# A change to a kernel

A Trainium2 kernel in raw Bass. Each change is traced through the code before it is run; then its result is given, and at the end why.

## The inputs

From the reference program:

~~~python
D_MODEL = 1024
BATCH = 1
SEQ = 1024
DEPTH = 1
N_MLA_HEADS = 4
MLA_NOPE_DIM = 64
MLA_ROPE_DIM = 32
MLA_QK_DIM = MLA_NOPE_DIM + MLA_ROPE_DIM
MLA_V_DIM = 64
MLA_Q_RANK = 384
MLA_KV_RANK = 256
MLA_WIDTH = N_MLA_HEADS * MLA_V_DIM
N_FOX_HEADS = 4
FOX_HEAD_DIM = 64
FOX_WIDTH = N_FOX_HEADS * FOX_HEAD_DIM
FOX_FORGET_BIAS_INIT = 3.0
S5_GROUPS = 16
S5_GROUP_CH = 16
S5_STATE = 64
S5_WIDTH = S5_GROUPS * S5_GROUP_CH
N_BRANCHES = 3
BRANCH_WIDTH = 256
D_FF = 2816
CONV_WIDTH = 3
Q_BLOCK = 128
ROPE_THETA = 10000.0
NORM_EPS = 1e-6
NEG_INF = -1e30
IN_WIDTHS = (MLA_Q_RANK, MLA_KV_RANK, MLA_ROPE_DIM,
             FOX_WIDTH, FOX_WIDTH, FOX_WIDTH, N_FOX_HEADS,
             S5_WIDTH, N_BRANCHES * D_MODEL)
D_IN = sum(IN_WIDTHS)
kernel_name = "hybrid_mla_fox_s5_gated_trunk"
~~~

The reference program's inputs, by name, type and shape:

~~~text
x: float32 [1, 1024, 1024]
positions: int32 [1, 1024]
attn_norm_g: float32 [1, 1024]
w_in: float32 [1, 1024, 4772]
q_lat_norm_g: float32 [1, 384]
w_uq: float32 [1, 384, 4, 96]
kv_lat_norm_g: float32 [1, 256]
w_ukv: float32 [1, 256, 4, 128]
mla_q_norm_g: float32 [1, 96]
mla_k_norm_g: float32 [1, 96]
fox_q_norm_g: float32 [1, 64]
fox_k_norm_g: float32 [1, 64]
fox_f_bias: float32 [1, 4]
s5_lambda_re: float32 [1, 16, 64]
s5_lambda_im: float32 [1, 16, 64]
s5_b_re: float32 [1, 16, 64, 16]
s5_b_im: float32 [1, 16, 64, 16]
s5_c_re: float32 [1, 16, 16, 64]
s5_c_im: float32 [1, 16, 16, 64]
s5_d: float32 [1, 16, 16]
s5_log_step: float32 [1, 16]
s5_w_glu: float32 [1, 256, 256]
s5_b_glu: float32 [1, 256]
w_branch: float32 [1, 3, 256, 1024]
w_out: float32 [1, 1024, 1024]
ffn_norm_g: float32 [1, 1024]
w_up: float32 [1, 1024, 5632]
ffn_conv_w: float32 [1, 3, 5632]
w_down: float32 [1, 2816, 1024]
~~~

## The kernel

This version passes the check below. Parts that the changes do not touch are left out, as marked.

~~~python
from contextlib import ExitStack
import math
import numpy as np
import concourse.bass as bass
from concourse import mybir
F32 = mybir.dt.float32
F32R = mybir.dt.float32r
BF16 = mybir.dt.bfloat16
I32 = mybir.dt.int32
ALU = mybir.AluOpType
ACT = mybir.ActivationFunctionType
AX = mybir.AxisListType
P = 128
T, D, KD = 1024, 1024, 8
TT = T // P
BANK = 512
Q_RANK, KV_RANK = 384, 256
H, NOPE, ROPE = 4, 64, 32
QK = NOPE + ROPE
VD = 64
FH, FD = 4, 64
GR, GC, ST = 16, 16, 64
# ... lines 23 to 27 left out
KR = FD + 2 * FH + 2
# ... lines 29 to 32 left out
C_U = C_F + FH
# ... lines 34 to 52 left out
        self.gpsimd, self.sync, self.done, self.glu_scalar = gpsimd, sync, done, glu_scalar
# ... lines 54 to 61 left out
def setup(nc, ctx, ins):
# ... lines 63 to 86 left out
    m.ident = m.sb("ident", [P, P])
# ... lines 88 to 98 left out
    m.ps = ctx.enter_context(nc.psum_tensor("ps", [P, 8, BANK], F32))
    m.h_hi = cols(m.R, 0, KD, T)
    m.h_lo = cols(m.R, KD * T, KD, T)
    m.dve_step, m.pool_step = (Chain(ctx.enter_context(nc.semaphore(n))) for n in ("dve_step", "pool_step"))
# ... lines 103 to 105 left out
    m.scr_act = nc.dram_tensor("scr_act", (FF // P, P, T), F32, kind="Internal").ap()
    m.scr_lat = nc.dram_tensor("scr_lat", (P, TT * 672), F32, kind="Internal").ap()
    return m
def f32(ap):
    return ap.bitcast(F32)
class NormAndTurn:
    def __init__(self, m, tag, gain, squares_to, scaled_to):
        self.m, self.gain, self.squares_to, self.scaled_to = m, gain, squares_to, scaled_to
        self.rows = cols(m.F, 0, TT, D)
        self.sq_done, self.ms_done, self.rstd_done, self.scaled, self.turned, self.hi_done, self.done = (
            m.sem(f"{tag}_{n}") for n in ("sq", "ms", "rstd", "scaled", "turned", "hi", "lo"))
        self.ssq, self.rstd, self.expo = m.stat[:, 0:TT], m.stat[:, 8:8 + TT], m.stat[:, 16:16 + TT]
    def square(self, act, i):
        self.m.nc.scalar.activation(self.squares_to(i), self.rows[:, i, :], ACT.Square,
                                    accum_out=self.ssq[:, i:i + 1]).then_inc(self.sq_done, 1)
        act.wait_ge(self.sq_done, i + 1)
    def mean(self, dve, i):
        dve.wait_ge(self.sq_done, i + 1)
        self.m.nc.vector.tensor_scalar(self.ssq[:, i:i + 1], self.ssq[:, i:i + 1], 1.0 / D, EPS, ALU.mult, ALU.add).then_inc(self.ms_done, 1)
# ... lines 125 to 131 left out
    def scale(self, dve, i):
        dve.wait_ge(self.rstd_done, i + 1)
        self.m.nc.vector.tensor_scalar(self.scaled_to[:, i, :], self.rows[:, i, :], self.rstd[:, i:i + 1], None, ALU.mult).then_inc(self.scaled, 1)
    def keep_busy(self, n):
# ... lines 136 to 172 stand in the diff
    vec_in, row_in, vec_turned, vec_done, const = (m.sem(n) for n in ("vec_in", "row_in", "vec_turned", "vec_done", "const"))
    nrm = NormAndTurn(m, "attn", m.g_attn, lambda i: cols(m.R, 31744, D), cols(m.F, 0, TT, D))
    x_in = [m.sem(f"x_in{i}") for i in range(TT)]
    chunks = [(0, 420), (C_U, GR * GC)]
    PAIR = (420, 932)
    NW, PW, UW = 420, BANK, GR * GC
    ROW = 448
    HALF = KD // 2
# ... lines 181 to 184 left out
    RAW_AT = (13600, 15648, 11552)
    raw = [cols(m.F, at, HALF, NW) for at in RAW_AT[:2]]
    raw_u = [cols(m.F, at, HALF, UW) for at in RAW_AT[:2]]
    quarter = [cols(m.F, at, HALF, PW) for at in RAW_AT]
    W0 = 2 * KD * T
    S_AT = (W0, W0 + 2 * HALF * BANK)
    B_AT = (S_AT[1] + 2 * HALF * BANK, S_AT[1] + 2 * HALF * BANK + 2 * HALF * PW)
    s_hi, s_lo = ([cols(m.R, at + e * HALF * BANK, HALF, BANK) for at in S_AT] for e in range(2))
    s_sum = [cols(m.plain_in_r(f"pair_sum{i}", at + HALF * BANK, HALF * BANK), 0, HALF, BANK) for i, at in enumerate(S_AT)]
    spare = cols(m.F, 17696, 2, BANK)
    lat_junk = m.vecs[:, P:3 * P].bitcast(BF16)
    b_hi, b_lo = ([cols(m.R, at + e * HALF * PW, HALF, PW) for at in B_AT] for e in range(2))
# ... lines 197 to 203 stand in the diff
    lat_ssq, lat_expo, lat_rstd = m.stat[:, 24:40], m.stat[:, 40:56], m.statb[:, 0:2 * TT]
# ... lines 205 to 214 stand in the diff
        return a[:, HALF * inner:HALF * inner + HALF, BANK * tokens:BANK * tokens + BANK]
    PAIR_A = {1: [part(a, 0, 0) for a in (m.h_hi, m.h_lo)], 2: [part(a, 0, 1) for a in (m.h_hi, m.h_lo)],
              4: [part(a, 1, 1) for a in (m.h_hi, m.h_lo)]}
# ... lines 218 to 221 left out
    def b_split(n):
        return FIRST_SPLITS + n + 1
    def mm_of(j, t=3):
        return 4 * JOBS.index(j) + t + 1
# ... lines 226 to 239 left out
    def copied(n):
        return sum(len(pieces(i // TT, i % TT)) for i in range(n % 2, n + 1, 2))
# ... lines 242 to 254 left out
    scaled = m.fox_scaled = m.sem("fox_scaled")
    m.fox_bias = m.sem("fox_bias")
    m.fox_gain = [m.colv[:, 155 + i:156 + i] for i in range(2)]
# ... lines 258 to 267 stand in the diff
            sp.dma_start(m.scr_lat[:, cut], m.lat[:, 4 * half:4 * half + 4, :].rearrange("p a b -> p (a b)")).then_inc(m.lat_out, 16)
# ... lines 269 to 281 stand in the diff
            n = v.shape[1]
            sp.dma_start(m.rowg[:, at:at + n], v[0].partition_broadcast(P)).then_inc(row_in, 16)
            at += n
        for i, v in enumerate((m.ins["fox_q_norm_g"], m.ins["fox_k_norm_g"])):
# ... lines 286 to 292 stand in the diff
        load_quarter(1, 1, 2)
        sp.wait_ge(w_lo_done, b_split(1))
        load_quarter(0, 1, 1)
# ... lines 296 to 305 stand in the diff
        m.gate_fill.load(sp)
        sp.wait_ge(out_act, copied(tiles - 2))
        sp.wait_ge(out_dve, copied(tiles - 1))
        sp.dma_start(m.scr_u.rearrange("(t p) c -> p t c", p=P), m.u).then_inc(m.u_out, 16)
    def fox_power(pool, n):
        t = FOX_ORDER[n]
        at = slice(t * ndim, (t + 1) * ndim)
        pool.wait_ge(ms_done, n + 1)
        nc.gpsimd.tensor_tensor(rstd[:, at], ssq[:, at], flat(half_power)[:, 0:ndim], ALU.pow).then_inc(rstd_done, 1)
    def gpsimd(pool):
        m.pool_step.on(pool)
        m.pool_step(nc.gpsimd.memset(m.ident[:], 0.0))
# ... lines 318 to 347 left out
    def tensor(pe):
# ... lines 349 to 351 left out
        for j in range(CONV):
            nc.tensor.transpose(m.ps[:, 5, j * P:j * P + 44], m.vecs[0:44, j * P:(j + 1) * P], m.ident[0:44, 0:44])
        nc.tensor.transpose(m.ps[:, 5, 3 * P:3 * P + 67], m.vecs[0:67, 0:P], m.ident[0:67, 0:67]).then_inc(vec_turned, 1)
        def product(c, t, k, bank):
            width = chunks[c][1]
            hi, lo = (a[:, k, t * P:(t + 1) * P] for a in (m.h_hi, m.h_lo))
            wh, wl = w_hi[c % 2][:, k, 0:width], w_lo[c % 2][:, k, 0:width]
            o = m.ps[:, bank, 0:width]
            nc.tensor.matmul(o, hi, wh, start=(k == 0), stop=False)
            nc.tensor.matmul(o, hi, wl, start=False, stop=False)
            mm = nc.tensor.matmul(o, lo, wh, start=False, stop=(k == KD - 1))
# ... lines 363 to 385 stand in the diff
                pe.wait_ge(sum_lo, SUM_LO[j])
            hi, lo = PAIR_A[j]
            wh, wl = b_hi[1 - n % 2], b_lo[1 - n % 2]
            for t in range(4):
                if j == 2:
                    pe.wait_ge(out_act if t % 2 == 0 else out_dve, copied(4 + t))
# ... lines 392 to 395 left out
                o, cut, opens = m.ps[:, PAIR_BANK[j] + t, 0:PW], slice(t * P, (t + 1) * P), j in (1, 2, 7, 3)
                for k in range(HALF):
# ... lines 398 to 400 left out
                mm.then_inc(pair_mm, 1)
        for t in range(TT):
# ... lines 403 to 405 left out
            else:
                pe.wait_ge(out_act if n % 2 == 0 else out_dve, copied(n - 4))
            for k in range(KD):
                if t == 0 and k % HALF == 0:
                    pe.wait_ge(w_lo_done, b_split(6) + 1 + k // HALF)
# ... lines 411 to 416 left out
        pe.wait_ge(out_act, copied(LAST + 4))
        pe.wait_ge(out_dve, copied(LAST + 5))
    def scalar(act):
# ... lines 420 to 422 left out
        at = 44
        for v in (m.ins["attn_norm_g"], m.ins["ffn_norm_g"], m.ins["q_lat_norm_g"], m.ins["kv_lat_norm_g"], m.ins["s5_b_glu"]):
# ... lines 425 to 442 stand in the diff
                act.wait_ge(pair_mm, mm_of(JOBS[n - 2]))
            nc.scalar.activation(b_hi[1 - n % 2], quarter[RAW_OF[n]], ACT.Copy).then_inc(w_hi_done, 1)
        def sum_high(z, made, after, parts):
            act.wait_ge(sums_made, made)
            act.wait_ge(*after)
            for to, src in parts:
                nc.scalar.activation(to, src, ACT.Copy).then_inc(sum_hi, 1)
        def copy_block(j, tokens, half):
            for t in range(4):
                act.wait_ge(pair_mm, mm_of(j, t))
                for to, first, width in pair_pieces(half, 4 * tokens + t):
                    nc.scalar.activation(to, m.ps[:, PAIR_BANK[j] + t, first:first + width], ACT.Copy).then_inc(pair_copied, 1)
                yield
# ... lines 456 to 462 stand in the diff
            for i, (a, b) in enumerate(lat_parts):
# ... lines 464 to 468 left out
        def fox_square(n):
            t = FOX_ORDER[n]
            act.wait_ge(pair_added, adds((t // 4, 1), t % 4))
# ... lines 472 to 499 stand in the diff
            next(p1), next(p1), next(p1)
# ... lines 501 to 510 left out
            sum_high(0, 3, (pair_mm, mm_of(7)), ((s_hi[0][:, 0:2], spare),))
# ... lines 512 to 517 left out
            sum_high(1, 5, (pair_mm, mm_of(6)), ((s_hi[1], s_sum[1]),))
            p5 = copy_block(5, 0, 1)
            for t in range(4):
# ... lines 521 to 527 stand in the diff
            act.wait_ge(z_done, 1)
# ... lines 529 to 535 stand in the diff
                    nc.scalar.activation(to, m.ps[:, 4 + n % 4, first:first + width], ACT.Copy).then_inc(out_act, 1)
# ... lines 537 to 540 left out
            if n == TT - 1:
                pair()
    def vector(dve):
        step = m.dve_step.on(dve)
        V = nc.vector
# ... lines 546 to 583 left out
        def fox_scale(n):
            t = FOX_ORDER[n]
            dve.wait_ge(rstd_done, n + 1)
            if n == 0:
# ... lines 588 to 598 stand in the diff
        def b_sum(n, to, x, y, op):
            if n:
                dve.wait_ge(b_sums, n)
# ... lines 602 to 608 stand in the diff
                ins = V.tensor_tensor(to, to, a21[1][:, cut], ALU.subtract)
# ... lines 610 to 619 left out
        def third_sum(cut, to):
            step(V.tensor_tensor(to, a21[0][:, cut], a22[0][:, cut], ALU.add))
            step(V.tensor_tensor(to, to, a21[1][:, cut], ALU.add))
            V.tensor_tensor(to, to, a22[1][:, cut], ALU.add).then_inc(sums_made, 1)
        def fourth_sum():
            z = s_sum[1]
            dve.wait_ge(pair_mm, mm_of(6))
# ... lines 627 to 633 left out
        def add_block(j, tokens, half, t, after):
            dve.wait_ge(pair_mm, mm_of(j, t))
            dve.wait_ge(pair_copied, copies(after, t))
            for to, first, width in pair_pieces(half, 4 * tokens + t):
                V.tensor_tensor(to, m.ps[:, PAIR_BANK[j] + t, first:first + width], to, ALU.add).then_inc(pair_added, 1)
# ... lines 639 to 650 left out
        def pair():
            low, high, whole = slice(0, 2), slice(2, 4), slice(0, 4)
# ... lines 653 to 660 left out
            sum_low(1, 3, whole, s_sum[1])
# ... lines 662 to 668 stand in the diff
            lat_scales(0)
            split_b(4)
            dve.wait_ge(pair_mm, mm_of(7))
# ... lines 672 to 677 left out
            sum_low(1, 6, whole, s_sum[1])
# ... lines 679 to 685 stand in the diff
            lat_scales(1)
# ... lines 687 to 693 left out
            forget_logs()
# ... lines 695 to 741 stand in the diff
            if n in SUMS_AT:
# ... lines 743 to 747 left out
            if n % 2 == 1:
                dve.wait_ge(prod, n + 1)
                for to, first, width in pieces(n // TT, n % TT):
                    nc.vector.tensor_copy(to, m.ps[:, 4 + n % 4, first:first + width]).then_inc(out_dve, 1)
            if n == TT - 1:
                pair()
            if n == LAST + 5:
# ... lines 755 to 761 stand in the diff
        self.m = m
        self.banks = [banks[i % len(banks)] for units, banks in plan for i in range(2 * units)]
        self.count = len(self.banks) // 2
        at = 2 * KD * T
        self.raw, self.stage = cols(m.F, 17920, KD, P), cols(m.F, 17408, BANK)
        at += 12 * T
        self.w_hi = [cols(m.R, at + 2 * i * T, KD, P) for i in range(2)]
        self.w_lo = [cols(m.R, at + (2 * i + 1) * T, KD, P) for i in range(2)]
        self.w_in, self.hi, self.lo, self.half_mm, self.out, self.stored = (
            m.lasting_sem(f"gate_{n}") for n in ("w_in", "hi", "lo", "mm", "out", "stored"))
        self.at = {"pe": 0, "act": 0}
        self.copied = self.split = self.loaded = self.saved = 0
        self.w_src = m.ins["w_in"][0].rearrange("(k p) n -> p k n", p=P)
    def load(self, sp):
        u, self.loaded = self.loaded, self.loaded + 1
        if u < self.count:
# ... lines 778 to 780 left out
            sp.dma_start(self.raw, self.w_src[:, :, C_G + n * D + d * P:C_G + n * D + (d + 1) * P]).then_inc(self.w_in, 16)
# ... lines 782 to 793 left out
    def tensor(self, pe, n):
        m, nc = self.m, self.m.nc
        for i in range(self.at["pe"], self.at["pe"] + n):
# ... lines 797 to 805 left out
            src = (m.h_hi, m.h_lo, m.h_hi)[which]
# ... lines 807 to 865 left out
    hi = slice(VD * (h % 2), VD * (h % 2) + VD)
    lo = slice(VD - VD * (h % 2), 2 * VD - VD * (h % 2))
    return vv[h][:, :, hi], vv[h][:, :, lo]
class Attention:
    def __init__(self, m, tag, kd, q_of, k_of, vv, q_t, k_t, p_buf, pt, osum, branch, ready, fill, table, gain=None, v_ready=None, numbers=None, rows_ready=None, later=None):
        self.m, self.kd, self.q_of, self.k_of, self.vv, self.q_t, self.k_t = m, kd, q_of, k_of, vv, q_t, k_t
        self.p_buf, self.pt, self.osum, self.branch, self.ready, self.fill = p_buf, pt, osum, branch, ready, fill
        self.opening, self.table, self.gain, self.v_ready = OPENING[branch], table, gain, v_ready
# ... lines 874 to 881 left out
        self.S = [m.ps[:, 2 * i:2 * i + 2, :].rearrange("p b n -> p (b n)") for i in range(2)]
        fills = [(w, 0, 0) for w in "qk"]
# ... lines 884 to 886 left out
        self.fills = fills
        self.upto = {f[:2]: n + 1 for n, f in enumerate(fills)}
        self.at = {f: n for n, f in enumerate(fills)}
# ... lines 890 to 912 left out
    def turn(self, pe, f):
        nc, m, x = self.m.nc, self.m, self.fills[f]
        if f >= 2:
            pe.wait_ge(self.lo, f - 1)
        bank = m.ps[:, 4 + f % 2, :]
        if x[0] == "p":
            _, s, a, n = x
            for j in range(n):
                tr = nc.tensor.transpose(bank[:, j * P:(j + 1) * P], self.p_buf[s % 2][:, (a + j) * P:(a + j + 1) * P], m.ident[:])
        else:
            what, h, half = x
            if h == 0:
                self.ready(pe, what, half)
            elif self.rows_ready:
                self.rows_ready(pe, what, h)
            src = self.q_of if what == "q" else self.k_of
            for j in range(4):
                tr = nc.tensor.transpose(bank[0:self.kd, j * P:(j + 1) * P], src(h, 4 * half + j), m.ident[:])
        tr.then_inc(self.turned, 1)
# ... lines 932 to 938 left out
        S = self.S[s % 2]
# ... lines 940 to 947 left out
    def values(self, pe, n):
# ... lines 949 to 956 left out
        first, second = self.kept_at(2 * p), self.kept_at(2 * p + 1)
        o = m.ps[:, 6, (p % 2) * 2 * P:(p % 2 + 1) * 2 * P].rearrange("p (t q) -> p t q", q=P)
        last = 2 * p + 1
        for j in range(last + 1):
            tiles, to = (slice(first, second + 1, second - first), o) if j < last else (slice(second, second + 1), o[:, 1:2, :])
# ... lines 962 to 1000 left out
    def place(self, f):
# ... lines 1002 to 1006 left out
        what, h, half = x
        to = self.q_t if what == "q" else self.k_t
        return [t[0:self.kd, half * BANK:(half + 1) * BANK] for t in to], self.m.ps[0:self.kd, 4 + f % 2, :]
    def split_hi(self, act, f):
# ... lines 1011 to 1019 left out
        (hi, _), src = self.place(f)
        gain = self.gain["qk".index(x[0])] if self.gain and x[0] in "qk" else 1.0
        self.m.nc.scalar.activation(hi, src, ACT.Copy, scale=gain).then_inc(self.hi, 1)
    def exponent(self, act, s):
# ... lines 1024 to 1030 left out
        self.m.nc.scalar.activation(self.p_buf[b][:, 0:keys], self.S[b][:, 0:keys], ACT.Exp, bias=self.nmax[:, b:b + 1],
                                    scale=1.0 if self.mask_of(s) is None else -1.0, accum_out=self.rsum[:, b:b + 1]).then_inc(self.exped, 1)
    def out_rows(self, g):
        h, half = divmod(g, 2)
# ... lines 1035 to 1038 left out
        h, half, main, other = self.out_rows(g)
# ... lines 1040 to 1044 left out
        h, half, _, _ = self.out_rows(g)
# ... lines 1046 to 1087 left out
        S, least, mask = self.S[b][:, 0:keys], self.nmax[:, b:b + 1], self.mask_of(s)
# ... lines 1089 to 1095 left out
        V = self.m.nc.vector
# ... lines 1097 to 1101 left out
        (hi, lo), src = self.place(f)
        dve.wait_ge(self.hi, f + 1)
        what = self.fills[f][0]
        if self.gain and what in "qk":
# ... lines 1106 to 1110 left out
        h, half, main, _ = self.out_rows(g)
# ... lines 1112 to 1115 left out
        h, half, _, _ = self.out_rows(g)
# ... lines 1117 to 1120 left out
    def vector(self, dve, between=lambda dve: None, second=lambda what: None):
# ... lines 1122 to 1127 left out
        for s in range(ATT_STEPS + 1):
            h, i = divmod(s, TT)
            last = h + 1 >= H
# ... lines 1131 to 1155 left out
class PairedScores(Attention):
# ... lines 1157 to 1162 left out
    def turn(self, pe, f):
        nc, m, x = self.m.nc, self.m, self.fills[f]
        if f >= 2:
            pe.wait_ge(self.lo, f - 1)
        bank = m.ps[:, 4 + f % 2, :]
        if x[0] == "p":
            _, s, a, n = x
            for j in range(n):
                tr = nc.tensor.transpose(bank[:, j * P:(j + 1) * P], self.p_buf[s % 2][:, (a + j) * P:(a + j + 1) * P], m.ident[:])
        else:
            what, h, half = x
            if h == 0:
                self.ready(pe, what, half)
            rows, first = (KR, 0) if what == "q" else (FD, FH)
            for j in range(4):
                tr = nc.tensor.transpose(bank[0:rows, j * P:(j + 1) * P], m.aug[:, 4 * half + j, first + h, 0:rows], m.ident[:])
        tr.then_inc(self.turned, 1)
# ... lines 1180 to 1189 left out
        keys, at = (i + 1) * P, slice(i * P, (i + 1) * P)
        S = self.S[s % 2]
# ... lines 1192 to 1199 left out
    def place(self, f):
# ... lines 1201 to 1203 left out
        cut, bank = slice(x[2] * BANK, (x[2] + 1) * BANK), self.m.ps[:, 4 + f % 2, :]
# ... lines 1205 to 1209 left out
    def split_hi(self, act, f):
# ... lines 1211 to 1217 left out
        (hi, _), src = self.place(f)
        gain = self.gain_of(f, KR if x[0] == "q" else FD)
        self.m.nc.scalar.activation(hi, src, ACT.Copy, scale=gain).then_inc(self.hi, 1)
# ... lines 1221 to 1230 left out
        (hi, lo), src = self.place(f)
# ... lines 1232 to 1235 left out
        cut = slice(half * BANK, (half + 1) * BANK)
# ... lines 1237 to 1291 left out
        cut = slice(half * BANK, (half + 1) * BANK)
# ... lines 1293 to 1321 left out
    V = nc.vector
# ... lines 1323 to 1325 left out
        step(V.scalar_tensor_tensor(out=ang, in0=turns, scalar=-part, in1=ang, op0=ALU.mult, op1=ALU.add))
    step(V.tensor_scalar(ang, ang, PI32, -PI32, ALU.min, ALU.max))
    step(V.scalar_tensor_tensor(out=absang, in0=ang, scalar=-1.0, in1=ang, op0=ALU.mult, op1=ALU.min))
    return V.tensor_scalar(absang, absang, math.pi / 2, None, ALU.add)
def stage_mla(m, proj, fox, fox_att):
# ... lines 1331 to 1338 left out
    w_lo = [cols(m.split_in_f(f"mla_w_lo{i}", at, r * n), 0, r, n) for i, (at, r, n) in enumerate(((15360, 3, H * QK), (16512, 1, 512), (6608, 1, 512)))]
    w_hi = [cols(m.R, W0 + 10 * T, 3, H * QK)] + [cols(m.R, W0 + at, 1, H * 2 * NOPE) for at in (7 * T, 7 * T + 512)]
# ... lines 1341 to 1362 left out
    lat_in, w_in, pos_in, const, pos_t, ms_done, rstd_done, ang_done, rope_done, w_hi_done, w_lo_done, filled, lat_hi_done, lat_lo_done, q_prod, kv_prod, q_out, kv_out, k_out, v_hi, prep = (
# ... lines 1364 to 1367 left out
    gain = [m.colv[0:QK, 157 + i:158 + i] for i in range(2)]
# ... lines 1369 to 1379 left out
    def scale(which, h, half, V=nc.vector, step=m.dve_step):
        a, g = ((k, gk), (q, gq))[which]
        if half is None:
            x, r = a[:, :, h, :].rearrange("p (f t) d -> p f t d", f=2), rstd[:, :, which, :, h].unsqueeze(3).to_broadcast([P, 2, PAIRS, QK])
            tiles = slice(0, TT)
        else:
            tiles = slice(PAIRS * half, PAIRS * (half + 1))
            x, r = a[:, tiles, h, :], rstd[:, half, which, :, h].unsqueeze(2).to_broadcast([P, PAIRS, QK])
        step(V.tensor_tensor(x, x, r, ALU.mult))
        x = a[:, tiles, h, NOPE:QK]
        step(V.tensor_tensor(x, x, g[:, NOPE:QK].unsqueeze(1).to_broadcast([P, x.shape[1], ROPE]), ALU.mult))
    def rope(which, h, tiles, sn, cs, tmp, V=nc.vector, step=m.dve_step):
# ... lines 1392 to 1415 left out
        for h, which, turned in LATER[s]:
# ... lines 1417 to 1552 left out
    def tensor(pe):
# ... lines 1554 to 1571 left out
        def product(o, r, w, row, t, first, last):
            cut = slice(t * P, (t + 1) * P)
            for n, (x, y) in enumerate(((lat_hi[:, r, cut], w_hi[w]), (lat_hi[:, r, cut], w_lo[w]), (lat_lo[r][:, cut], w_hi[w]))):
                mm = nc.tensor.matmul(o, x, y[:, row, :], start=(first and n == 0), stop=(last and n == 2))
            return mm
# ... lines 1577 to 1600 left out
        V = nc.vector
# ... lines 1602 to 1675 left out
def s5(m, past, mla_att):
# ... lines 1677 to 1699 left out
    at = [16640]
# ... lines 1701 to 1719 left out
    ps = m.ps
# ... lines 1721 to 1725 left out
        first = 8 * (bank % 2) + bank // 2
# ... lines 1727 to 1823 left out
    def tensor(pe, between):
        I = m.ident
# ... lines 1826 to 1854 left out
        for j in range(J):
            for i, mat in enumerate((m_re, m_im)):
                for g2, r in enumerate(HALF_ROWS):
                    bank, cut = bank_of(2 * j + g2)
# ... lines 1859 to 1873 left out
        for g in range(GR):
            bank, cut = bank_of(g)
            nc.tensor.matmul(ps[:, 4 + bank, cut], u_t[:, g, :], toep[:, g, :], start=(cut.start == 0), stop=False, skip_group_check=True)
        pe.wait_ge(s["s_rdy"], 1)
        for j in range(J):
            for i, mat in enumerate((m_re, m_im)):
                for g2, r in enumerate(HALF_ROWS):
                    bank, cut = bank_of(2 * j + g2)
# ... lines 1882 to 1905 left out
        V = nc.vector
# ... lines 1907 to 2042 left out
class UpProjection:
# ... lines 2044 to 2046 left out
    HK = KD // 2
    PAIRS = FF // P
    def __init__(self, m):
        self.m = m
        HK, HT = self.HK, BANK
# ... lines 2052 to 2058 left out
        self.raw = [cols(m.F, 16896, 2, 2, HK, P), cols(m.plain_in_r("up_raw1", 28672, 2 * T), 0, 2, 2, HK, P)]
# ... lines 2060 to 2064 left out
        self.hi = {j: m.sem(f"up_w{j}_hi") for j in range(1, 8)}
        self.lo = {j: m.sem(f"up_w{j}_lo") for j in range(1, 8)}
# ... lines 2067 to 2073 left out
        self.src = m.ins["w_up"][0].rearrange("(h k p) n -> p h k n", p=P, h=2)
# ... lines 2075 to 2085 left out
        raw = self.raw[i % 2]
# ... lines 2087 to 2121 left out
        at = 44 * j + g * self.PAIRS + i
# ... lines 2123 to 2140 left out
        V, raw = self.m.nc.vector, self.raw[i % 2]
# ... lines 2142 to 2145 left out
        V.scalar_tensor_tensor(out=self.s[0], in0=raw[:, 1, 0], scalar=-1.0, in1=raw[:, 1, 1], op0=ALU.mult, op1=ALU.subtract).then_inc(self.s_done[1], 1)
        dve.wait_ge(self.s_done[1], i + 1)
        V.scalar_tensor_tensor(out=self.s[1], in0=self.s[0], scalar=-1.0, in1=raw[:, 0, 0], op0=ALU.mult, op1=ALU.subtract).then_inc(self.s_done[2], 1)
    def weight_sums_second(self, dve, i):
        V, raw = self.m.nc.vector, self.raw[i % 2]
# ... lines 2151 to 2174 left out
        V = self.m.nc.vector
        dve.wait_ge((self.scaled_g, self.scaled_v)[g], i + 1)
        V.scalar_tensor_tensor(out=c[:, 1:], in0=up[:, 0:T - 1], scalar=self.tap(1, g, i), in1=c[:, 1:], op0=ALU.mult, op1=ALU.add).then_inc(self.mid, 1)
        self.mids += 1
        dve.wait_ge(self.mid, self.mids)
        V.scalar_tensor_tensor(out=c[:, 2:], in0=up[:, 0:T - 2], scalar=self.tap(0, g, i), in1=c[:, 2:], op0=ALU.mult,
                               op1=ALU.add).then_inc((self.conv_g, self.conv_v)[g], 1)
# ... lines 2182 to 2187 left out
    def product(self, pe, j, i, parts=range(HK)):
        nc = self.m.nc
        if parts[0] == 0:
            pe.wait_ge(self.lo[j], i + 1)
            if j in (1, 2, 7) and i >= 2:
                pe.wait_ge({1: self.c12, 2: self.c11, 7: self.c21}[j], i - 1)
            if j in (3, 4, 5, 6):
                pe.wait_ge({3: self.u4_out, 4: self.p7_out, 5: self.u2_out, 6: self.p1_out}[j], i + 1)
        o = self.bank(self.SUMS[j], i)
        for k in parts:
            for n, (w, h) in enumerate(((0, 0), (0, 1), (1, 0))):
                mm = nc.tensor.matmul(o, self.w[j][w][:, k, :], self.h[j][k][h], start=(j in self.OPENS and k == 0 and n == 0),
                                      stop=(k == self.HK - 1 and n == 2), skip_group_check=True)
        if parts[-1] == self.HK - 1:
            mm.then_inc(self.mm[j], 1)
class DownProjection:
    ORDER = (2, 1, 7, 6, 4, 5, 3)
    HF = FF // P // 2
# ... lines 2206 to 2212 left out
    def __init__(self, m, up, row_trips):
# ... lines 2214 to 2217 left out
        H = self.HF * BANK
        self.at = {"a21": 0, "b12": H, "b22": 2 * H, "a11": 3 * H, "b11": 4 * H, "a22": 5 * H}
        self.slots = self.F0 + 8192
        self.x, self.c1, self.c2 = (cols(self.all, self.F0 + 1024 + i * 4 * BANK, 4, BANK) for i in range(3))
        self.x_in, self.res_in = row_trips[0], row_trips[2:2 + self.CHUNKS]
        self.slot_in = [m.sem(f"down_slot_in{i}") for i in range(self.SLOTS)]
        self.wide_in = [(row_trips[1], 16), (up.w_in[0], 16 * FF // P), (up.w_in[1], 16 * FF // P), (m.sem("down_wide_in"), 0)]
        self.hi, self.lo, self.mm, self.summed, self.copied, self.added, self.last, self.saved = (
            m.sem(f"down_{n}") for n in ("hi", "lo", "mm", "summed", "copied", "added", "last", "saved"))
        order = [x for n in range(self.STEPS) for x in self.sums_at(n)]
        self.made = {x: n + 1 for n, x in enumerate(order)}
    def sums_at(self, n):
        HF, C = self.HF, self.CHUNKS
        out = []
        for what, first, per, count in (("s3", 19, 2, C), ("t3", 20, 2, C), ("t2", 28, 2, C), ("s2", 29, 2, C), ("t4", 41, 1, HF),
                                        ("s1", 50, 2, C), ("t1", 51, 2, C), ("s4", 63, 1, HF)):
# ... lines 2234 to 2243 left out
        at = {x: y + k * BANK for x, y in self.at.items()}
# ... lines 2245 to 2266 left out
        to = self.all[:, self.slot(j, k):self.slot(j, k) + BANK]
# ... lines 2268 to 2271 left out
        src = self.m.scr_act[f][:, 0:BANK] if features else self.m.ins["w_down"][0, f * P:(f + 1) * P, 0:BANK]
# ... lines 2273 to 2279 left out
        to = [self.chunk(name, c)[:, 0:n * BANK].rearrange("p (f n) -> p f n", n=BANK) for name in ("a21", "b12")]
# ... lines 2281 to 2283 left out
        half, other = int(name[1 if name[0] == "b" else 2]) - 1, int(name[2 if name[0] == "b" else 1]) - 1
        f, n = half * self.HF + 2 * c, min(2, self.HF - 2 * c)
        cut = slice(other * BANK, (other + 1) * BANK)
# ... lines 2287 to 2312 left out
        to = self.m.ins["out"][0, r * BANK:(r + 1) * BANK, c * BANK:(c + 1) * BANK].rearrange("(t p) n -> p t n", p=P)
# ... lines 2314 to 2349 left out
    def sum(self, dve, what, c):
        V, Q = self.m.nc.vector, self.chunk
        last = min(2 * c + 1, self.HF - 1)
        if what == "s3":
            dve.wait_ge(self.res_in[c], 16 + 80)
            dve.wait_ge(self.lo, self.step_of(1, last) + 1)
            ins = V.tensor_tensor(Q("a11", c), Q("a11", c), Q("a21", c), ALU.subtract)
        elif what == "t3":
            dve.wait_ge(self.res_in[c], 16 + 80)
            ins = V.tensor_tensor(Q("b12", c), Q("b22", c), Q("b12", c), ALU.subtract)
# ... lines 2360 to 2451 left out
    nc, ps = m.nc, m.ps
# ... lines 2453 to 2460 left out
    raw = [cols(m.F, at, 2, P) for at in (8192, 8448, 17920)]
# ... lines 2462 to 2470 left out
    w_hi = [cols(m.R, at, 2, P) for at in w_at]
# ... lines 2472 to 2497 left out
    def split(act, it, u):
        if u >= UNITS:
            it, u = it + 1, u - UNITS
        after(act, w_in[u % DEEP], (it * (UNITS // DEEP) + u // DEEP + 1) * 16)
        after(act, proj_mm, it * UNITS + u - (DEEP - 1))
        nc.scalar.activation(w_hi[u % DEEP], raw[u % DEEP], ACT.Copy).then_inc(hi_done, 1)
# ... lines 2504 to 2683 left out
            def square(t):
                act.wait_ge(x_add, 2 * t + 2)
                if t == 0:
                    act.wait_ge(wo_lo_done, KD)
                A(junk, rows[:, t, :], ACT.Square, accum_out=ssq[:, t:t + 1]).then_inc(sq_done, 1)
                act.wait_ge(sq_done, t + 1)
# ... lines 2690 to 2838 left out
            def mean(t):
                dve.wait_ge(sq_done, t + 1)
                V.tensor_scalar(ssq[:, t:t + 1], ssq[:, t:t + 1], 1.0 / D, EPS, ALU.mult, ALU.add).then_inc(ms_done, 1)
            def scale(t):
                dve.wait_ge(rstd_done, t + 1)
                dve.wait_ge(row_trips[t], 16)
                if t in (0, 4):
                    dve.wait_ge(gain_in, 16 * (t // 4 + 1))
                r = rows[:, t, :].rearrange("p (k f) -> p k f", f=P)
                V.scalar_tensor_tensor(out=r, in0=r, scalar=rstd[:, t:t + 1], in1=gain_row[t // 4], op0=ALU.mult, op1=ALU.mult).then_inc(scaled, 1)
# ... lines 2849 to 3034 left out
            def turn(k, half, bank):
                for j in range(4):
                    tr = nc.tensor.transpose(ps[:, bank, j * P:(j + 1) * P], rows[:, 4 * half + j, k * P:(k + 1) * P], m.ident[:])
                return tr
# ... lines 3039 to 3128 left out
~~~

## The check

Each version is built for the chip and then run in the instruction-level simulator with its race detector on. The run must end, and the outputs must be finite and agree with the reference within bounds. A version can fail by a data race, a semaphore race, a deadlock, NaN or inf, wrong values, a read of memory that it has not written, or a refusal by the build. The simulator fills memory that was never written with NaN and refuses most reads of bytes that still belong to an earlier tile.

## Change 1, to the kernel above

~~~diff
--- before.py
+++ after.py
@@ -136,37 +136,56 @@
         wide = self.m.identb[:].unsqueeze(1).to_broadcast([P, 4, P])
         for _ in range(n):
             self.m.nc.tensor.matmul(self.m.ps[:, 6, :], self.m.identb[:], wide, start=True, stop=True, skip_group_check=True)
+    PAIR = 2 * P
     def turn_first(self, pe):
-        for j in range(4):
+        for j in range(2):
             self.keep_busy(BUSY[j])
             pe.wait_ge(self.scaled, j + 1)
-            for n in range(4):
-                t = self.m.nc.tensor.transpose(self.m.ps[:, n, j * P:(j + 1) * P], self.scaled_to[:, j, n * P:(n + 1) * P], self.m.ident[:])
-                if j == 3:
+            for bank in range(4):
+                for k in (bank, bank + 4):
+                    at = (k // 4) * self.PAIR + j * P
+                    t = self.m.nc.tensor.transpose(self.m.ps[:, bank, at:at + P], self.scaled_to[:, j, k * P:(k + 1) * P], self.m.ident[:])
+                if j == 1:
                     t.then_inc(self.turned, 1)
+    def turn_pair(self, pe, fills):
+        pe.wait_ge(self.scaled, 4)
+        for f in fills:
+            bank = f - 4
+            pe.wait_ge(self.done, bank + 5)
+            for i in range(2):
+                for j in range(2):
+                    at, k = i * self.PAIR + j * P, 4 * i + bank
+                    t = self.m.nc.tensor.transpose(self.m.ps[:, bank, at:at + P], self.scaled_to[:, 2 + j, k * P:(k + 1) * P], self.m.ident[:])
+            t.then_inc(self.turned, 1)
     def turn(self, pe, fills):
-        for n in fills:
-            half, k = divmod(n, KD)
+        for f in fills:
+            k = f - 8
             if k == 0:
-                pe.wait_ge(self.scaled, 4 * half + 4)
-            if n >= 4:
-                pe.wait_ge(self.done, n - 3)
+                pe.wait_ge(self.scaled, TT)
+            pe.wait_ge(self.done, KD + k + 5 if k < 4 else 2 * KD + k - 3)
             for j in range(4):
-                t = self.m.nc.tensor.transpose(self.m.ps[:, n % 4, j * P:(j + 1) * P],
-                                               self.scaled_to[:, 4 * half + j, k * P:(k + 1) * P], self.m.ident[:])
+                t = self.m.nc.tensor.transpose(self.m.ps[:, f % 4, j * P:(j + 1) * P],
+                                               self.scaled_to[:, 4 + j, k * P:(k + 1) * P], self.m.ident[:])
             t.then_inc(self.turned, 1)
-    def hi(self, act, fills):
-        for n in fills:
-            half, k = divmod(n, KD)
-            act.wait_ge(self.turned, n + 1)
-            self.m.nc.scalar.activation(self.m.h_hi[:, k, half * BANK:(half + 1) * BANK], self.m.ps[:, n % 4, :],
-                                        ACT.Copy, scale=self.gain[:, k:k + 1]).then_inc(self.hi_done, 1)
-    def lo(self, dve, fills):
-        for n in fills:
-            half, k = divmod(n, KD)
-            cut = slice(half * BANK, (half + 1) * BANK)
+    def split_of(self, n):
+        if n < 2 * KD:
+            pair, k = divmod(n, KD)
+            at = (k // 4) * self.PAIR
+            return 4 * pair + k % 4, k, slice(pair * self.PAIR, (pair + 1) * self.PAIR), self.m.ps[:, k % 4, at:at + self.PAIR]
+        k = n - 2 * KD
+        return 8 + k, k, slice(BANK, 2 * BANK), self.m.ps[:, k % 4, :]
+    def hi(self, act, splits):
+        for n in splits:
+            f, k, cut, src = self.split_of(n)
+            act.wait_ge(self.turned, f + 1)
+            if n < 2 * KD and k >= 4:
+                act.wait_ge(self.done, n - 3)
+            self.m.nc.scalar.activation(self.m.h_hi[:, k, cut], src, ACT.Copy, scale=self.gain[:, k:k + 1]).then_inc(self.hi_done, 1)
+    def lo(self, dve, splits):
+        for n in splits:
+            f, k, cut, src = self.split_of(n)
             dve.wait_ge(self.hi_done, n + 1)
-            self.m.nc.vector.scalar_tensor_tensor(out=self.m.h_lo[:, k, cut], in0=self.m.ps[:, n % 4, :], scalar=self.gain[:, k:k + 1],
+            self.m.nc.vector.scalar_tensor_tensor(out=self.m.h_lo[:, k, cut], in0=src, scalar=self.gain[:, k:k + 1],
                                                   in1=f32(self.m.h_hi[:, k, cut]), op0=ALU.mult, op1=ALU.subtract).then_inc(self.done, 1)
 def stage_load_norm_project(m):
     nc = m.nc
@@ -197,7 +216,7 @@
     w_hi = [cols(m.R, W0, KD, ROW)[:, :, 0:NW], cols(m.R, S_AT[0], KD, UW)]
     w_lo = [cols(m.R, W0 + KD * ROW, KD, ROW)[:, :, 0:NW], cols(m.R, B_AT[0], KD, UW)]
     raw_in = [m.sem(f"pw_in{i}") for i in range(3)]
-    FIRST = ((0, 1), (1, 2), (2, 4))
+    FIRST = ((0, 1), (1, 2), (2, 4), (4, 6), (6, 8))
     first_in = [m.sem(f"pw_first_in{i}") for i in range(len(FIRST))]
     w_hi_done, w_lo_done, prod, out_act, out_dve = (m.sem(n) for n in ("pw_hi", "pw_lo", "p_prod", "p_act", "p_dve"))
     m.lat_out, m.u_out = m.sem("lat_out"), m.sem("u_out")
@@ -205,10 +224,9 @@
     lat_parts = ((0, Q_RANK), (Q_RANK, Q_RANK + KV_RANK))
     lat_sq, lat_ms, lat_rstd_done, lat_normed = (m.sem(f"p_lat_{n}") for n in ("sq", "ms", "rstd", "normed"))
     w_src = m.ins["w_in"][0].rearrange("(k p) n -> p k n", p=P)
-    EXTRA = len(FIRST) - 1
     JOBS = (1, 2, 7, 6, 4, 5, 3)
     RAW_OF = (0, 1, 1, 0, 1, 0, 2)
-    FIRST_SPLITS = len(FIRST) + 1
+    FIRST_SPLITS = len(FIRST)
     pair_mm, pair_copied, pair_added, b_sums, sums_made, sum_hi, sum_lo = (
         m.sem(f"pair_{n}") for n in ("mm", "copied", "added", "b_sums", "sums_made", "sum_hi", "sum_lo"))
     def part(a, tokens, inner):
@@ -258,10 +276,9 @@
     m.prod_all = lambda eng: eng.wait_ge(prod, tiles)
     m.gate_fill = GateFill(m, GATE_PLAN)
     def sync(sp):
-        def weights(c, half):
-            first, n = chunks[c]
-            to = (raw, raw_u)[c][half]
-            sp.dma_start(to, w_src[:, HALF * half:HALF * half + HALF, first:first + n]).then_inc(raw_in[half], 16)
+        def weights_u(half):
+            first, n = chunks[1]
+            sp.dma_start(raw_u[half], w_src[:, HALF * half:HALF * half + HALF, first:first + n]).then_inc(raw_in[half], 16)
         def store_lat(half):
             sp.wait_ge(lat_normed, TT * (half + 1))
             cut = slice(half * TT // 2 * 672, (half + 1) * TT // 2 * 672)
@@ -269,13 +286,13 @@
         def load_quarter(inner, half, place):
             first = PAIR[half]
             sp.dma_start(quarter[place], w_src[:, HALF * inner:HALF * inner + HALF, first:first + PW]).then_inc(raw_in[place], 16)
-        for i in range(4):
+        for i in range(2):
             sp.dma_start(nrm.rows[:, i, :], m.ins["x"][0, i * P:(i + 1) * P, :]).then_inc(x_in[i], 16)
         n = chunks[0][1]
         for (a, b), done in zip(FIRST, first_in):
-            sp.dma_start(raw[0][:, a:b, 0:n], w_src[:, a:b, 0:n]).then_inc(done, 16)
-        weights(0, 1)
-        for i in range(4, TT):
+            at = a % HALF
+            sp.dma_start(raw[a // HALF][:, at:at + b - a, 0:n], w_src[:, a:b, 0:n]).then_inc(done, 16)
+        for i in range(2, TT):
             sp.dma_start(nrm.rows[:, i, :], m.ins["x"][0, i * P:(i + 1) * P, :]).then_inc(x_in[i], 16)
         at = 0
         for v in (m.ins["mla_q_norm_g"], m.ins["mla_k_norm_g"], m.ins["fox_q_norm_g"], m.ins["fox_k_norm_g"], m.ins["fox_f_bias"]):
@@ -286,7 +303,7 @@
             sp.dma_start(m.colv[0:FD, 155 + i:156 + i], v[0].rearrange("(d o) -> d o", o=1)).then_inc(row_in, 16)
         for i, v in enumerate((m.ins["mla_q_norm_g"], m.ins["mla_k_norm_g"])):
             sp.dma_start(m.colv[0:NOPE, 157 + i:158 + i], v[0, 0:NOPE].rearrange("(d o) -> d o", o=1)).then_inc(row_in, 16)
-        sp.wait_ge(w_lo_done, len(FIRST))
+        sp.wait_ge(w_lo_done, 3)
         load_quarter(0, 0, 0)
         sp.wait_ge(w_lo_done, FIRST_SPLITS)
         load_quarter(1, 0, 1)
@@ -296,10 +313,10 @@
         sp.wait_ge(w_lo_done, b_split(2))
         load_quarter(1, 0, 1)
         sp.wait_ge(w_lo_done, b_split(4))
-        weights(1, 1)
+        weights_u(1)
         store_lat(0)
         sp.wait_ge(w_lo_done, b_split(5))
-        weights(1, 0)
+        weights_u(0)
         sp.wait_ge(w_lo_done, b_split(6))
         m.gate_fill.load(sp)
         store_lat(1)
@@ -363,23 +380,32 @@
             if k == KD - 1:
                 mm.then_inc(prod, 1)
         nrm.turn_first(pe)
-        nrm.keep_busy(BUSY[4])
-        for half in range(2):
-            if half:
-                nrm.turn(pe, range(KD + 4, 2 * KD))
-            for k in range(KD):
-                pe.wait_ge(nrm.done, half * KD + k + 1)
-                if half == 0:
-                    pe.wait_ge(w_lo_done, (1, 2, 3, 3)[k] if k < HALF else 2 + EXTRA)
-                    if k == 0:
-                        pe.wait_ge(vec_done, 2)
-                for j in range(4):
-                    t = 4 * half + j
-                    if half and k == 0:
-                        pe.wait_ge(out_act if t % 2 == 0 else out_dve, copied(t - 4))
-                    product(0, t, k, 4 + j)
-                if half == 0:
-                    nrm.turn(pe, [k + 4])
+        nrm.keep_busy(BUSY[2])
+        pe.wait_ge(vec_done, 2)
+        for k in range(KD):
+            pe.wait_ge(nrm.done, k + 1)
+            pe.wait_ge(w_lo_done, (1, 2, 3, 3, 4, 4, 5, 5)[k])
+            for t in range(2):
+                product(0, t, k, 4 + t)
+            if k == KD - 2:
+                nrm.turn_pair(pe, (4, 5))
+        nrm.turn_pair(pe, (6, 7))
+        for k in range(KD):
+            pe.wait_ge(nrm.done, KD + k + 1)
+            for t in range(2, 4):
+                product(0, t, k, 4 + t)
+            if k >= 4:
+                nrm.turn(pe, [k + 4])
+        for k in range(KD):
+            pe.wait_ge(nrm.done, 2 * KD + k + 1)
+            for t in range(4, TT):
+                if k == 0:
+                    pe.wait_ge(out_act if t % 2 == 0 else out_dve, copied(t - 4))
+                product(0, t, k, t)
+                if k == 0 and t == 5:
+                    nrm.turn(pe, [12])
+            if k < 3:
+                nrm.turn(pe, [13 + k])
         for n, j in enumerate(JOBS):
             pe.wait_ge(w_lo_done, b_split(n))
             if j in SUM_LO:
@@ -425,18 +451,13 @@
             n = v.shape[1] // P
             act.dma_start(m.vecs[at:at + n, 0:P], v[0].rearrange("(r c) -> r c", c=P)).then_inc(vec_in, 16)
             at += n
-        def split(c, half):
-            if c == 0:
-                act.wait_ge(raw_in[1], 16)
-                src = raw[1]
-            else:
-                act.wait_ge(raw_in[half], (32, 80)[half])
-                act.wait_ge(pair_mm, mm_of(5))
-                src = raw_u[half]
-            nc.scalar.activation(w_hi[c][:, HALF * half:HALF * half + HALF, :], src, ACT.Copy).then_inc(w_hi_done, 1)
+        def split_u(half):
+            act.wait_ge(raw_in[half], (32, 64)[half])
+            act.wait_ge(pair_mm, mm_of(5))
+            nc.scalar.activation(w_hi[1][:, HALF * half:HALF * half + HALF, :], raw_u[half], ACT.Copy).then_inc(w_hi_done, 1)
         def split_b(n):
             if n in (0, 1, 6):
-                act.wait_ge(raw_in[RAW_OF[n]], {0: 16, 1: 32, 6: 16}[n])
+                act.wait_ge(raw_in[RAW_OF[n]], {0: 16, 1: 16, 6: 16}[n])
             else:
                 act.wait_ge(b_sums, n - 1)
             if n >= 2:
@@ -456,7 +477,8 @@
         def split_first(i):
             (a, b), n = FIRST[i], chunks[0][1]
             act.wait_ge(first_in[i], 16)
-            nc.scalar.activation(w_hi[0][:, a:b, 0:n], raw[0][:, a:b, 0:n], ACT.Copy).then_inc(w_hi_done, 1)
+            at = a % HALF
+            nc.scalar.activation(w_hi[0][:, a:b, 0:n], raw[a // HALF][:, at:at + b - a, 0:n], ACT.Copy).then_inc(w_hi_done, 1)
         def lat_squares(t):
             act.wait_ge((out_act, out_dve)[t % 2], copied(t))
             act.wait_ge(pair_added, adds((t // 4, 0), t % 4))
@@ -472,28 +494,29 @@
             if n >= 2:
                 act.wait_ge(ms_done, n - 1)
             nc.scalar.activation(sq[n % 2].rearrange("p g d -> p (g d)"), m.fqk[:, t, :], ACT.Square).then_inc(sq_done, 1)
-        for i in range(4):
+        def square(i):
             act.wait_ge(x_in[i], 16)
             nrm.square(act, i)
-        split_first(0)
+        square(0), square(1)
+        split_first(0), split_first(1), split_first(2)
         act.wait_ge(vec_done, 2)
-        split_first(1)
-        split_first(2)
-        nrm.hi(act, range(2))
-        split(0, 1)
-        nrm.hi(act, range(2, 4))
-        for i in (4, 5):
-            act.wait_ge(x_in[i], 16)
-            nrm.square(act, i)
-        for i in (6, 7):
-            nrm.hi(act, [i - 2])
-            act.wait_ge(x_in[i], 16)
-            nrm.square(act, i)
-        nrm.hi(act, [6])
+        nrm.hi(act, range(4))
+        split_first(3)
+        nrm.hi(act, range(4, 6))
+        square(2)
+        split_first(4)
+        square(3)
+        nrm.hi(act, range(6, 8))
+        square(4), square(5)
+        nrm.hi(act, range(8, 12))
+        square(6)
+        nrm.hi(act, range(12, 14))
+        square(7)
+        nrm.hi(act, range(14, 16))
         split_b(0)
-        nrm.hi(act, [7])
+        nrm.hi(act, range(16, 18))
         split_b(1)
-        nrm.hi(act, range(KD, KD + 4))
+        nrm.hi(act, range(18, 20))
         def pair():
             sum_high(0, 1, (prod, TT), ((s_hi[0][:, 0:2], spare), (s_hi[0][:, 2:4], s_sum[1][:, 2:4])))
             p1 = copy_block(1, 0, 0)
@@ -521,7 +544,7 @@
                 next(p5)
                 if t < 3:
                     lat_squares(4 + t)
-            split(1, 0), split(1, 1)
+            split_u(0), split_u(1)
             lat_squares(7)
             for n in range(4):
                 fox_square(n)
@@ -529,7 +552,7 @@
             nc.scalar.activation(e, ez, ACT.Exp).then_inc(e_done, 1)
         for n in range(tiles):
             if n == 4:
-                nrm.hi(act, range(KD + 4, 2 * KD))
+                nrm.hi(act, range(20, 24))
             if n % 2 == 0:
                 act.wait_ge(prod, n + 1)
                 for to, first, width in pieces(n // TT, n % TT):
@@ -588,11 +611,10 @@
                 dve.wait_ge(m.lat_out, 32)
             V.tensor_tensor(m.aug[:, t, :, 0:FD], m.fqk[:, t, :].rearrange("p (g d) -> p g d", d=FD),
                             rstd[:, t * ndim:(t + 1) * ndim].unsqueeze(2).to_broadcast([P, ndim, FD]), ALU.mult).then_inc(scaled, 1)
-        def split(c, half):
-            dve.wait_ge(w_hi_done, FIRST_SPLITS if c == 0 else b_split(6) + 1 + half)
-            src = raw[1] if c == 0 else raw_u[half]
+        def split_u(half):
+            dve.wait_ge(w_hi_done, b_split(6) + 1 + half)
             cut = slice(HALF * half, HALF * half + HALF)
-            V.tensor_tensor(w_lo[c][:, cut, :], src, f32(w_hi[c][:, cut, :]), ALU.subtract).then_inc(w_lo_done, 1)
+            V.tensor_tensor(w_lo[1][:, cut, :], raw_u[half], f32(w_hi[1][:, cut, :]), ALU.subtract).then_inc(w_lo_done, 1)
         def split_b(n):
             dve.wait_ge(w_hi_done, b_split(n))
             V.tensor_tensor(b_lo[1 - n % 2], quarter[RAW_OF[n]], f32(b_hi[1 - n % 2]), ALU.subtract).then_inc(w_lo_done, 1)
@@ -602,7 +624,7 @@
             V.tensor_tensor(quarter[to], quarter[x], quarter[y], op).then_inc(b_sums, 1)
         a11, a12, a21, a22 = ([f32(part(a, t, i)) for a in (m.h_hi, m.h_lo)] for t in range(2) for i in range(2))
         def first_sum():
-            dve.wait_ge(nrm.done, 2 * KD)
+            dve.wait_ge(nrm.done, 3 * KD)
             for cut, to in ((slice(0, 2), spare), (slice(2, 4), s_sum[1][:, 2:4])):
                 step(V.tensor_tensor(to, a11[0][:, cut], a21[0][:, cut], ALU.subtract))
                 step(V.tensor_tensor(to, to, a11[1][:, cut], ALU.add))
@@ -662,7 +684,7 @@
             for t in range(2, 4):
                 add_block(2, 0, 0, t, 1)
             split_b(3)
-            dve.wait_ge(raw_in[1], 64)
+            dve.wait_ge(raw_in[1], 48)
             b_sum(2, 1, 1, 0, ALU.subtract)
             b_sum(3, 0, 2, 0, ALU.subtract)
             lat_means(0)
@@ -679,7 +701,7 @@
             split_b(6)
             for t in range(3):
                 add_block(5, 1, 1, t, 5)
-            split(1, 0), split(1, 1)
+            split_u(0), split_u(1)
             add_block(5, 1, 1, 3, 5)
             lat_means(1)
             add_block(3, 0, 1, 0, 5)
@@ -695,47 +717,53 @@
         def split_first(i):
             (a, b), n = FIRST[i], chunks[0][1]
             dve.wait_ge(w_hi_done, i + 1)
-            nc.vector.tensor_tensor(w_lo[0][:, a:b, 0:n], raw[0][:, a:b, 0:n], f32(w_hi[0][:, a:b, 0:n]), ALU.subtract).then_inc(w_lo_done, 1)
-        def norms(first, last):
-            nrm.mean(dve, first)
-            for i in range(first, last):
-                if i + 1 < last:
-                    nrm.mean(dve, i + 1)
-                nrm.scale(dve, i)
+            at = a % HALF
+            nc.vector.tensor_tensor(w_lo[0][:, a:b, 0:n], raw[a // HALF][:, at:at + b - a, 0:n], f32(w_hi[0][:, a:b, 0:n]), ALU.subtract).then_inc(w_lo_done, 1)
         SUMS_AT = {LAST: (4,), LAST + 2: (5, 6), LAST + 4: (7,)}
         SCALES_AT = {LAST + 2: (0, 1), LAST + 4: (2, 3, 4), LAST + 6: (5, 6, 7)}
-        norms(0, 2)
+        nrm.mean(dve, 0)
+        nrm.mean(dve, 1)
+        nrm.scale(dve, 0)
         dve.wait_ge(vec_turned, 1)
         nc.vector.tensor_copy(m.conv_w, m.ps[:, 5, 0:3 * P].rearrange("p (j c) -> p j c", j=CONV)[:, :, 0:44]).then_inc(vec_done, 1)
         nc.vector.tensor_copy(m.colv[:, 132:155], m.ps[:, 5, 3 * P + 44:3 * P + 67]).then_inc(vec_done, 1)
+        nrm.scale(dve, 1)
+        dve.wait_ge(vec_done, 2)
+        for k in range(2):
+            split_first(k)
+            nrm.lo(dve, [k])
+        split_first(2)
+        nrm.lo(dve, range(2, 4))
+        split_first(3)
+        nrm.lo(dve, range(4, 6))
         nrm.mean(dve, 2)
+        split_first(4)
         nrm.mean(dve, 3)
         nrm.scale(dve, 2)
-        split_first(0)
+        nrm.lo(dve, [6])
         nrm.scale(dve, 3)
-        dve.wait_ge(vec_done, 2)
-        split_first(1)
-        nrm.lo(dve, range(2))
-        split_first(2)
-        split(0, 1)
-        nrm.lo(dve, range(2, 4))
-        norms(4, 6)
-        nrm.lo(dve, [4])
+        nrm.lo(dve, [7])
+        nrm.mean(dve, 4)
+        nrm.mean(dve, 5)
+        nrm.lo(dve, range(8, 10))
+        nrm.scale(dve, 4)
+        nrm.lo(dve, range(10, 12))
+        nrm.scale(dve, 5)
         nrm.mean(dve, 6)
-        nrm.lo(dve, [5])
+        nrm.lo(dve, range(12, 14))
         nrm.scale(dve, 6)
         nrm.mean(dve, 7)
-        nrm.lo(dve, [6])
+        nrm.lo(dve, range(14, 16))
         nrm.scale(dve, 7)
         split_b(0)
-        nrm.lo(dve, [7])
+        nrm.lo(dve, range(16, 18))
         split_b(1)
-        nrm.lo(dve, range(KD, KD + 4))
+        nrm.lo(dve, range(18, 20))
         for n in range(tiles):
             if n == 4:
-                nrm.lo(dve, range(KD + 4, 2 * KD))
+                nrm.lo(dve, range(20, 24))
                 first_sum()
-                dve.wait_ge(raw_in[1], 48)
+                dve.wait_ge(raw_in[1], 32)
                 dve.wait_ge(raw_in[2], 16)
                 b_sum(0, 1, 2, 1, ALU.subtract)
                 b_sum(1, 0, 1, 0, ALU.add)
@@ -755,7 +783,7 @@
                 forget_sums()
     m.fox_aug_ready = aug_ready
     return Programs(scalar, vector, tensor, gpsimd, sync)
-WARM, BUSY = 14, (0, 2, 5, 2, 5)
+WARM, BUSY = 14, (0, 2, 3)
 class GateFill:
     PER_HALF = 3 * KD
     def __init__(self, m, plan):
~~~

### Trace

1. Hunks, in order.
- `turn_first`: 2 token tiles, all 8 k; banks 0-3, k and k+4 share a bank at columns 0 and 256; `turned` 1-4.
- `turn_pair` (new): tiles 2,3 into bank f-4; waits `scaled` 4, `done` bank+5; `turned` 5-8.
- `turn`: tiles 4-7, fills 8-15, whole bank f%4; new `done` waits.
- `split_of`, `hi`, `lo`: 24 splits; `hi` gains a wait on `done` n-3.
- `FIRST` has 5 pieces, `FIRST_SPLITS` = 5 (was 4).
- `sync`: `weights(0,1)` removed, so `raw_in[1]` loses 16; x tiles 2-7 load later; first wait `w_lo_done` 3.
- `tensor`: three product loops, banks 4-5, 6-7, 4-7.
- `scalar`, `vector`: new orders; `raw_in[1]` waits 16, 32, 48, 64; `first_sum` waits 24.
- `BUSY` has 3 entries.

2. Split map. n=0: f0, k0, tokens 0:256, bank 0 columns 0:256. n=5: f1, k5, bank 1 columns 256:512. n=8: f4, k0, tokens 256:512. n=15: f7, k7, bank 3 upper half. n=16: f8, tokens 512:1024; n=23: f15, bank 3. The writers put k at `(k // 4) * PAIR + j * P` in bank k%4, and `turn_pair` uses k = 4i+bank, tile 2+j. Layouts agree, and every column read is written first. Shapes [128,256] on both sides. `BUSY[0..2]` are in range.

3. Do the `turned` counts mean what `hi` assumes? In `turn_first` the increment sits at the `for bank` level under `j == 1`, on the last transpose of that bank: 1-4. PE order is fills 4,5, then 6,7, then 8-11, 12, 13-15, so fill f gives f+1. The Trainium skill ("PSUM — Partial Sum Buffer") states that matmuls complete in program order, so the last increment covers the earlier transposes.

4. Can ScalarE and VectorE meet in one bank? The same page says two engines on one bank collide, reads included. hi(n) and lo(n): `dve.wait_ge(self.hi_done, n + 1)`. hi(k+4) against lo(k) in the same bank: n=4 waits `done` 1 = lo(0); n=7 waits 4; n=12 waits 9 = lo(8); n=15 waits 12. hi(8) follows `turned` 5, which followed `done` 5. No overlap.

5. PE overwriting banks 0-3. Bank b is last read by lo(b+4), `done` b+5, as `turn_pair` waits. Fill 8+k (k<4): last reader lo(12+k) gives 13+k = `KD + k + 5`. Fill 12 (k=4): last reader lo(16) gives 17 = 16+4-3; fill 15 waits 20 = lo(19). Each wait is exact. Later pair jobs follow `done` 24 on PE.

6. Products. Loop 1 at k waits `done` k+1 and `w_lo_done` (1,2,3,3,4,4,5,5): pieces (0,1),(1,2),(2,4),(4,6),(6,8) give increments 1-5 in that order on VectorE, before any `split_b`. Loop 2 waits 9+k, loop 3 waits 17+k. `prod` rises for tiles 0,1, then 2,3, then 4-7; tile n sits in bank 4+n%4 (tile 4 in bank 4, tile 7 in bank 7). Bank 5 is freed by `vec_done` 2. Bank 6 holds `keep_busy` output, all issued before loop 2's `start=(k == 0)`. Interleaved transposes touch banks 0-3 only, so the open groups in 4-7 keep their bits. Loop 3 waits `copied(t - 4)` before reusing a bank.

7. `raw` addressing. Piece (2,4): raw[0][:, 2:4]; (4,6): at 0, raw[1][:, 0:2]; (6,8): raw[1][:, 2:4]. Source rows match `w_hi[0][:, a:b]`. quarter[0] (13600 to 15648) covers raw[0] only; `w_lo_done` 3 means lo pieces 0-2 done, and each followed its hi. quarter[1] at 15648 loads after 5. Both overwrites are guarded.

8. `raw_in[1]` ledger: `load_quarter(1, 0, 1)` after split 5 gives 16 (`split_b(1)`); `load_quarter(0, 1, 1)` after `b_split(1)` = 7 gives 32; the load after `b_split(2)` gives 48; `weights_u(1)` gives 64. The printed waits are 16, 32, 48, 64. Each load is issued behind a `w_lo_done` count reached after the earlier one was consumed. `raw_in[0]` and `raw_in[2]` keep 16/32 and 16 first. `b_split` shifts by one through `FIRST_SPLITS`; the printed users call it by name.

9. Deadlock in the opening. ScalarE: squares 0,1, pieces 0-2, `vec_done` 2, hi 0-3. VectorE: mean 0,1, scale 0, copies, scale 1, piece 0, lo 0. `turned` 1-4 needs only `scaled` 2. hi 4,5 need `done` 1,2; piece 3 precedes them on both engines. VectorE mean 2 needs square 2, piece 4, mean 3 needs square 3: ScalarE has that order. lo 6 needs hi 6 (`done` 3, met). PE k=6 needs `done` 7 and piece 5; `turn_pair(4,5)` needs `scaled` 4, which VectorE issues after lo 6, before lo 7. The GpSimd step from mean to `rstd_done` is left out. The chain advances.

10. Middle. `turn_pair(6,7)` needs `done` 7,8. ScalarE squares 4,5, then hi 8-11 on `turned` 5-8; VectorE mean 4,5, lo 8,9, scale 4, lo 10,11, scale 5. mean 6 follows square 6, issued after hi 11. hi 12,13 need 9,10; square 7; hi 14,15 need 11,12; lo 14,15 then scale 7. PE loop 2 at k=4: `done` 13, then fill 8 waits `scaled` 8. Scale 7 needs lo 15, which needs hi 15, which needs `turned` 8 only. No cycle; fills 9-11 need 14-16, already met.

11. End. `split_b(0)`, `split_b(1)` need loads gated by `w_lo_done` 3 and 5. hi 16-19 need `turned` 9-12. Both engines then copy tiles 0-3 (`prod` 4 after loop 2). Loop 3 k=0: `done` 17, copies of tiles 0,1, fill 12 (17), tiles 2,3, fill 13 (18); k=1 fill 14 (19); k=2 fill 15 (20). At n=4 ScalarE runs hi 20-23 on `turned` 13-16 before waiting for `prod` 5, and k=4 needs `done` 21. It completes.

12. Neighbours and removed waits. Square i reads `rows` after `x_in[i]`; scale writes in place after `sq_done` via mean. `squares_to` is R column 31744, width 1024. W0 = 16384; `w_lo[0]` ends at 16384+7168 = 23552; B_AT = 24576 and 28672, so b_lo[1] spans 30720 to 32768 and overlaps the junk squares. Is that a write race? b_lo[1] is written by VectorE `split_b(0)`, after `w_hi_done` 6, issued by ScalarE after square 7, which ends with `act.wait_ge(self.sq_done, i + 1)`; mean 7 also waits on it. Ordered. `gain` reads follow `vec_done` 2 on both engines. `first_sum` waits 24, after lo 23, which followed hi 23. The removed `split(0, 1)` took the `raw_in[1]` 16 wait with it; `first_in[3]`, `first_in[4]` now guard raw[1].

13. Weighing. No fault follows from the printed lines. Two more semaphores are taken; their total cannot be formed. The riskiest new access is hi(k+4) reading a bank that lo(k) also reads, closed by `act.wait_ge(self.done, n - 3)`, with `turn_pair`'s `bank + 5` closing the overwrite. The forecast is a pass.

Verdict before the run: it passes the check (chance of passing: 88 in 100).

### Result

The version passed the check. It also gave the right result on a Trainium2 chip.

## Why change 1 passed

A near version failed with a data race:

~~~text
PsumBankConflict: PSUM bank conflict (core 0): DVE READ(ps) and the earlier Activation READ(ps) both use PSUM bank 0, partitions 0-31, and nothing orders them: the earlier instruction is Activation instruction #13 and engine DVE is only synchronized with Activation instructions through #12.
Prior Instruction I-916 : ACT Activation wait:S[attn_turned]>=1 out=[dt.float32r@split_arena_set+1024:[[32768, 128], [1, 256]]] in=[dt.float32@ps_set+256:[[4096, 128], [1, 256]], 0, dt.float32@colv_set+133:[[160, 128], [1, 1]], 0] func=ActivationFunctionType.Copy  update:S[attn_hi]++1
[cut]
~~~

From that version to this one (the hunks that bear on the fault; 2 others are left out):

~~~diff
--- before.py
+++ after.py
@@ -142,8 +142,9 @@
             self.keep_busy(BUSY[j])
             pe.wait_ge(self.scaled, j + 1)
-            for k in range(KD):
-                at = (k % 2) * self.PAIR + j * P
-                t = self.m.nc.tensor.transpose(self.m.ps[:, k // 2, at:at + P], self.scaled_to[:, j, k * P:(k + 1) * P], self.m.ident[:])
-                if j == 1 and k % 2 == 1:
+            for bank in range(4):
+                for k in (bank, bank + 4):
+                    at = (k // 4) * self.PAIR + j * P
+                    t = self.m.nc.tensor.transpose(self.m.ps[:, bank, at:at + P], self.scaled_to[:, j, k * P:(k + 1) * P], self.m.ident[:])
+                if j == 1:
                     t.then_inc(self.turned, 1)
     def turn_pair(self, pe, fills):
@@ -151,8 +152,8 @@
         for f in fills:
             bank = f - 4
-            pe.wait_ge(self.done, 2 * bank + 2)
+            pe.wait_ge(self.done, bank + 5)
             for i in range(2):
                 for j in range(2):
-                    at, k = i * self.PAIR + j * P, 2 * bank + i
+                    at, k = i * self.PAIR + j * P, 4 * i + bank
                     t = self.m.nc.tensor.transpose(self.m.ps[:, bank, at:at + P], self.scaled_to[:, 2 + j, k * P:(k + 1) * P], self.m.ident[:])
             t.then_inc(self.turned, 1)
@@ -170,6 +171,6 @@
         if n < 2 * KD:
             pair, k = divmod(n, KD)
-            at = (k % 2) * self.PAIR
-            return 4 * pair + k // 2, k, slice(pair * self.PAIR, (pair + 1) * self.PAIR), self.m.ps[:, k // 2, at:at + self.PAIR]
+            at = (k // 4) * self.PAIR
+            return 4 * pair + k % 4, k, slice(pair * self.PAIR, (pair + 1) * self.PAIR), self.m.ps[:, k % 4, at:at + self.PAIR]
         k = n - 2 * KD
         return 8 + k, k, slice(BANK, 2 * BANK), self.m.ps[:, k % 4, :]
@@ -178,4 +179,6 @@
             f, k, cut, src = self.split_of(n)
             act.wait_ge(self.turned, f + 1)
+            if n < 2 * KD and k >= 4:
+                act.wait_ge(self.done, n - 3)
             self.m.nc.scalar.activation(self.m.h_hi[:, k, cut], src, ACT.Copy, scale=self.gain[:, k:k + 1]).then_inc(self.hi_done, 1)
     def lo(self, dve, splits):
~~~

The weak place is the PSUM bank that two splits now share. The Trainium skill ("PSUM — Partial Sum Buffer") states that two engines in one bank × quadrant collide, even when both read and the columns differ. The message applies the same rule.

The near version used bank `k // 2` at column `(k % 2) * self.PAIR`, so splits 0 and 1 both sat in bank 0, and both `hi` waited only for `turned` 1. I-916 waits on `attn_turned` >= 1 and reads `ps_set+256`: it is hi(1). The VectorE read is likely lo(0), whose `dve.wait_ge(self.hi_done, n + 1)` covers hi(0) but not hi(1). That fits "synchronized … through #12" against #13.

The passing version uses bank `k % 4` at `(k // 4) * self.PAIR`, so k shares a bank with k+4, and consecutive splits fall in different banks. `act.wait_ge(self.done, n - 3)` then holds hi(4) until `done` 1, which is lo(0), and hi(15) until `done` 12, which is lo(11). In `turn_pair`, `bank + 5` waits for lo(bank+4), the last reader of the bank before the overwrite.

The new layout without the added wait is not run; by the code, hi(4) needs only `turned` 1 and would be unordered against lo(0).

The trace in hindsight. Step 4 decided it: it tested ScalarE against VectorE per bank and closed on `act.wait_ge(self.done, n - 3)`, the hazard the near version hit. Step 5 closed the overwrites with exact counts.

One false statement, in step 10: hi 15 "needs `turned` 8 only". With n=15 and k=7 it also waits for `done` 12, which lo(11) supplies earlier, so no cycle follows. Step 9 also has a slip of label: the "piece 5" that PE needs at k=6 is `w_lo_done` 5, which is piece 4 in that step's own numbering from 0.

Step 9 rested on the left-out GpSimd step to `rstd_done`; steps 6 and 11 rested on `copied`, whose `pieces` is left out. The pass settles these, and step 13's doubt about the two extra semaphores.

To carry over. When a change packs two transposed blocks into one PSUM bank that ScalarE and VectorE both read, list the readers per bank rather than per column range. Check that ScalarE's read of the second block waits for VectorE's read of the first, or the other way round.
